# Two-layer trunk: attention, gated linear attention, two MLPs and norms

A Trainium2 kernel in Tile, and a series of changes to it. Each change is traced through the code, then its result is given.

The kernel runs an attention layer and a gated linear attention layer, each followed by an MLP, on 1024 rows of width 1024. Float32 operands of the dense products are split into a rounded high part and a remainder, and `mm3` adds three products in a PSUM bank that the vector engine then empties. Tiles come from rings shared by tag, such as `k4` with 25 slots and `ps` with 8 banks. Work is placed by hand: `at` and `advance` run callbacks on a clock, `later` and `tick` run delayed stages, and `steps` holds work woven between products. `Weights` loads raw weight tiles, splits them ahead of use up to `W.limit` outstanding pairs, and hands them out through `W.take`.

## The inputs

The reference program's inputs, by name, type and shape:

~~~text
x: float32 [1, 1024, 1024]
norm_mix_w: float32 [2, 1024]
norm_mlp_w: float32 [2, 1024]
final_norm_w: float32 [1024]
attn_w_in: float32 [1, 1024, 9216]
attn_w_out: float32 [1, 1024, 1024]
gla_w_in: float32 [1, 1024, 3088]
gla_w_gate_up: float32 [1, 16, 512]
gla_b_gate: float32 [1, 512]
gla_norm_w: float32 [1, 256]
gla_w_out: float32 [1, 1024, 1024]
mlp_w_up: float32 [2, 1024, 4096]
mlp_w_down: float32 [2, 4096, 1024]
~~~

## The kernel

This version passes the check below. Parts that the changes do not touch are left out, as marked.

~~~python
import math
from collections import deque
from contextlib import ExitStack
import concourse.bass as bass
import concourse.tile as tile
from concourse import mybir
from concourse._compat import with_exitstack
F32 = mybir.dt.float32
F32R = mybir.dt.float32r
BF16 = mybir.dt.bfloat16
U32 = mybir.dt.uint32
AF = mybir.ActivationFunctionType
OP = mybir.AluOpType
AX = mybir.AxisListType
PSUM = bass.MemoryType.PSUM
DRAM = bass.MemoryType.DRAM
P = 128
D = 1024
S = 1024
NB = S // P
KT = D // P
HEADS = 8
HD = 128
AW = HEADS * HD
NG = 3
FF = 4096
EPS = 1e-5
GH = 4
DK = 128
DV = 256
RANK = 16
CH = 64
GNORM = 16.0
NEG = -1e30
RAW = 4
@with_exitstack
def hybrid_trunk(ctx, tc, x, norm_mix, norm_mlp, norm_fin, a_in, a_out, g_in, g_up, g_b, g_nw,
# ... lines 38 to 40 left out
    cst = ctx.enter_context(tc.tile_pool(name="cst", bufs=1))
    wk = ctx.enter_context(tc.tile_pool(name="wk", bufs=1))
    psp = ctx.enter_context(tc.tile_pool(name="psp", bufs=8, space=PSUM))
    drp = ctx.enter_context(tc.tile_pool(name="drp", bufs=1, space=DRAM))
    ctx.enter_context(tc.manual_schedule())
    def h8(shape, dt, name):
        return wk.tile(shape, dt, name=name, tag="h8", bufs=12)
    def k4(shape, dt, name):
        return wk.tile(shape, dt, name=name, tag="k4", bufs=25)
    def t2(shape, dt, name):
        return wk.tile(shape, dt, name=name, tag="t2", bufs=8)
    def r6(shape, name):
        return wk.tile(shape, F32, name=name, tag="r6", bufs=1)
    def sm(shape, name):
        return wk.tile(shape, F32, name=name, tag="sm", bufs=19)
    def bank(name):
        return psp.tile([P, 512], F32, name=name, tag="ps", bufs=8)
# ... lines 58 to 60 left out
    steps = deque()
    def later(n, fn):
        timed.append((now[0] + n, fn))
    def run_due():
# ... lines 65 to 70 left out
    def tick():
        now[0] += 1
        run_due()
        for _ in range(rate[0]):
            if steps:
                steps.popleft()()
        W.pump()
    def faster(n):
        rate[0] = n
# ... lines 80 to 88 left out
    class Weights:
        def __init__(self):
# ... lines 91 to 95 left out
            self.freed = 0
            self.limit = 5
            self.second = dve
            self.parts = {}
            self.raws = {}
        def add(self, src, by=None):
            self.slots.append(src)
            self.by.append(by)
        def dma(self):
            n = self.ndma
            if n < len(self.slots):
                self.ndma += 1
                src = self.slots[n]
                self.raws[n] = k4([P] + list(src.shape[1:]), F32, "raw")
                sp.dma_start(self.raws[n], src)
        def prep(self, eng=dve):
            n = self.nprep
            while self.ndma <= n:
                self.dma()
            src = self.raws.pop(n)
            self.nprep += 1
            if src.shape[-1] == RANK:
                both = self.both = k4([P, KT, 6 * RANK], F32R, "wboth")
                hi, lo = both[:, :, :RANK], both[:, :, RANK:2 * RANK]
            else:
                hi = k4(list(src.shape), F32R, "whi")
                lo = k4(list(src.shape), F32R, "wlo")
            by = self.by[n]
            if by is None:
                act.activation(hi, src, AF.Copy)
                eng.tensor_tensor(lo, src, hi.bitcast(F32), op=OP.subtract)
            else:
                act.activation(hi, src, AF.Copy, scale=by)
                eng.scalar_tensor_tensor(lo, src, by, hi.bitcast(F32), op0=OP.mult, op1=OP.subtract)
            if src.shape[-1] == RANK:
                for i in range(1, 3):
                    act.activation(both[:, :, 2 * RANK * i:2 * RANK * i + 2 * RANK], both[:, :, :2 * RANK], AF.Copy)
            self.parts[n] = (hi, lo)
        def pump(self):
            while self.ndma < min(self.nprep + RAW, len(self.slots)):
                self.dma()
            n = min(2, len(self.slots) - self.nprep, self.limit - self.nprep + self.freed)
            if n == 2:
                self.prep(dve)
            if n > 0:
                self.prep(self.second)
        def take(self, n):
            while self.nprep < self.used + n:
                self.prep(dve)
            got = [self.parts.pop(i) for i in range(self.used, self.used + n)]
            self.used += n
            return got
        def free(self, n):
            self.freed += n
    W = Weights()
    def cols(w, c0, n, k0=0, nk=KT):
        return w.rearrange("(kt p) c -> p kt c", p=P)[:, k0:k0 + nk, c0:c0 + n]
    def add_two(w, c0, c1):
        W.add(cols(w, c0, 128))
        W.add(cols(w, c1, 128))
    def add_rows(w, k0, by=None):
        for k in range(2):
            W.add(w[P * (k0 + k):P * (k0 + k + 1), :], by and by(k0 + k))
    a_in, a_out, g_in, g_out = a_in[0], a_out[0], g_in[0], g_out[0]
    def plan_gla():
        W.add(cols(g_in, 3072, RANK))
        for h in range(GH):
            add_two(g_in, 512 + DK * h, DK * h)
        for k in range(0, KT, 2):
            add_rows(g_out, k, lambda kt: gnw[:, kt % 2:kt % 2 + 1])
    ident = cst.tile([P, P], F32, name="ident")
    masks = cst.tile([P, 384], F32, name="masks")
# ... lines 168 to 171 left out
    def mm3(ps, sh, sl, mh, ml, start, stop):
        pe.matmul(ps, sh, mh, start=start, stop=False)
        pe.matmul(ps, sh, ml, start=False, stop=False)
        pe.matmul(ps, sl, mh, start=False, stop=stop)
    def split(hi, lo, src, on_act=True):
        if on_act:
# ... lines 178 to 199 left out
        return rstd_of(ss, n, 1.0 / D)
    def norm_scale(rows, wbc, order=(0, 512), step=512, y=None):
        y = row_rstd(rows) if y is None else y
        xn = [k4([P, D], F32, "xn") for _ in rows]
        for c in order:
            sl = slice(c, c + step)
            for i, r in enumerate(rows):
                dve.scalar_tensor_tensor(xn[i][:, sl], r[:, sl], y[:, i:i + 1], wbc[:, sl], op0=OP.mult, op1=OP.mult)
        return xn
    def transpose_pair(src, hi, lo):
        ps = bank("pT").rearrange("p (k t) -> p k t", k=2)
        for k in range(2):
            for i in range(2):
                pe.transpose(ps[:, k, 128 * i:128 * i + 128], src(k, i), ident)
        split(hi, lo, ps)
    def dense_T(w, hT, half, done, more=None, first=None):
        ps = bank("pd")
        for kt in range(KT):
            a, b = hT[half][kt // 4].parts(kt % 4)
            mm3(ps, w[0][:, kt, :], w[1][:, kt, :], a, b, kt == 0, kt == KT - 1)
            if kt == 3:
                tick()
            if more and kt == 1 and steps:
                steps.popleft()()
            if more and kt == 5:
                more()
            if first and kt == 2:
                first()
        done(ps)
        tick()
    class Split:
        def __init__(self, hi, lo):
            self.hi, self.lo = hi, lo
        @staticmethod
        def at(tiles, k):
            n = 4 // len(tiles)
            return tiles[k // n][:, k % n, :]
        def parts(self, k):
            return self.at(self.hi, k), self.at(self.lo, k)
    def pieces(c, *sets):
        n = max(len(s) for s in sets)
        sl = slice(256 * c, 256 * c + 256)
        for j in range(n):
            yield tuple(s[j][:, :, sl] if len(s) == n else s[0][:, 2 * j:2 * j + 2, sl] for s in sets)
    class Halves:
        def __init__(self, xs, wbc, up, spill):
# ... lines 246 to 253 left out
        def norm(self, p, order=(0, 512), step=512):
            self.xn[p] = norm_scale([self.xs[p][:, 0, :], self.xs[p][:, 1, :]], self.wbc, order, step,
                                    self.y.pop(p, None))
            if self.spill is not None:
                sp.dma_start(self.spill[256 * p:256 * p + 256, :].rearrange("(i p) d -> p i d", p=P), self.xs[p])
        def turn(self, p, pairs=(0, 2, 1, 3)):
            if p % 2 == 0 and (p // 2, 0) not in self.a:
                for k in range(2):
                    self.a[p // 2, k] = self.one("a", F32)
            xn = self.xn[p]
            for kp in pairs:
                ps = bank("pT").rearrange("p (k t) -> p k t", k=2)
                for k in range(2):
                    for i in range(2):
                        c = 256 * kp + 128 * k
                        pe.transpose(ps[:, k, 128 * i:128 * i + 128], xn[i][:, c:c + 128], ident)
                dst = self.a[p // 2, kp // 2][0]
                act.activation(dst[:, 2 * (kp % 2):2 * (kp % 2) + 2, 256 * (p % 2):256 * (p % 2) + 256], ps, AF.Copy)
        def split(self, name, src, c, hi, lo):
            h = self.up.h
            if name not in h:
                h[name] = Split(hi(name + "h", F32R), lo(name + "l", F32R))
            s = h[name]
# ... lines 277 to 283 left out
        def cut(self, name, c):
            a = self.a
            src = {"a11": a.get((0, 0)), "a12": a.get((0, 1)), "a22": a.get((1, 1)),
                   "s1": getattr(self, "s1", None), "s2": getattr(self, "s2", None),
                   "s3": a.get((0, 0)), "s4": a.get((0, 1)), "a21": a.get((1, 0))}[name]
            small = name in ("s2", "s3", "s4")
            self.split(name, src, c, self.two if small and self.up.small else self.one, self.two if small else self.one)
# ... lines 291 to 304 left out
        def middle(self, tb):
            if tb == 3:
                self.turn(0)
            elif tb == 4:
                self.split("a11", self.a[0, 0], 0, self.one, self.one)
                self.split("a12", self.a[0, 1], 0, self.one, self.one)
            elif tb == 5:
                self.turn(1)
            elif tb == 6:
                self.split("a11", self.a[0, 0], 1, self.one, self.one)
                self.split("a12", self.a[0, 1], 1, self.one, self.one)
            elif tb == 7:
                self.turn(2)
        def after(self, tb):
            up = self.up
# ... lines 320 to 335 left out
            elif tb == 5:
                up.stage(0, 2)
        def finish(self):
            up, a = self.up, self.a
            P1, P2, P6, P5, P7, P4, P3 = range(7)
# ... lines 341 to 416 left out
    NP = FF // 256
    ORDER = ("a12", "a11", "s1", "s2", "s4", "s3", "a22")
    KEEP = ("a11", "a12", "a22", "s1", "s2", "s3", "s4")
    class Up:
        OPERANDS = ("a11", "a12", "s2", "s1", "s3", "a22", "s4")
# ... lines 422 to 427 left out
        def load(self, p):
            if p < NP:
                self.raw[p] = [k4([P, 4, 256], F32, "raw") for _ in range(2)]
                for k in range(2):
                    sp.dma_start(self.raw[p][k], cols(self.w, 256 * p, 256, 4 * k, 4))
# ... lines 433 to 446 left out
        def cut(self, hi, lo, src):
            act.activation(hi, src, AF.Copy)
            self.remain(lambda: dve.tensor_tensor(lo, src, hi.bitcast(F32), op=OP.subtract))
# ... lines 450 to 512 left out
        def square(self, r):
            act.activation(r, r, AF.Relu)
            act.activation(r, r, AF.Square)
        def done(self, p, s):
            st = self.st[p]
            if s == 0:
# ... lines 519 to 555 left out
        def store(self, p, i, t):
            sp.dma_start(acts[p // 2][i:i + t.shape[1], p % 2].rearrange("i p c -> p i c"), t)
        def sums(self, p):
            st = self.st.pop(p)
            c11, c12, rb = st["c11"], st["c12"], st["rb"]
            s = k4([P, 2, 512], F32, "s12")
            dve.tensor_tensor(s[:, 0, :], rb[:, 0, :], rb[:, 1, :], op=OP.add)
            dve.tensor_tensor(s[:, 1, :], s[:, 0, :], c11, op=OP.subtract)
            self.store(p, 3, s)
            u = k4([P, 2, 512], F32, "s34")
            dve.tensor_tensor(u[:, 0, :], c11, rb[:, 0, :], op=OP.subtract)
            dve.tensor_tensor(u[:, 1, :], c12, s[:, 1, :], op=OP.subtract)
            self.store(p, 5, u)
# ... lines 569 to 631 left out
    og = [drp.tile([S, NG, HD + 2], F32, name=f"og{h}") for h in range(HEADS)]
    oscr = drp.tile([S, D], F32, name="oscr")
    xscr = drp.tile([S, D], F32, name="xscr")
    xmid = drp.tile([S, D], F32, name="xmid")
    acts = [drp.tile([7, 2, P, 512], F32, name=f"acts{m}") for m in range(8)]
    vscr = drp.tile([S, NG, AW], F32, name="vscr")
    gvscr = drp.tile([S, D], F32, name="gvscr")
    ggscr = drp.tile([S, D], F32, name="ggscr")
    class Values:
        STEPS = 14 * NG
        small = False
        BLOCKS = ((1, 0), (0, 0), (0, 1), (1, 1), (1, 1), None, (1, 0))
# ... lines 644 to 649 left out
        def load(self, n):
            if n >= self.STEPS:
                return
            g, q, m = self.place(n)
            if q == 5:
                return
            k, c = self.BLOCKS[q]
            if q in (1, 2):
                t = self.kept[g, q, m] = k4([P, 2, 512], F32, "kept")
            else:
                t = self.raw[n] = k4([P, 2, 512], F32, "raw")
            w, c0 = self.source(g)
            sp.dma_start(t, cols(w, c0 + 512 * c, 512, 4 * k + 2 * m, 2))
        def source(self, g):
            return a_in, g * 3 * AW + 2 * AW
        def prep(self, n):
            if n < self.STEPS:
                self.rounded(n)
                self.remain(n)
# ... lines 669 to 728 left out
        def made(self, c, g, rows, cols):
            sp.dma_start(vscr[rows, g, cols], c)
        def sums(self, n):
            g, q, m = self.place(n)
            if q == 0 and g and m == 0:
                for t in range(4):
                    self.add("c21", "B", t, g - 1)
            for t in (2 * m, 2 * m + 1):
                if q == 1:
                    self.copy("c11", "B", t, g)
                elif q == 2:
                    self.add("c11", "A", t, g)
                elif q == 3:
                    self.copy("c22", "B", t, g)
                elif q == 4:
                    self.copy("c12", "A", t, g)
                elif q == 5:
                    self.add("c12", "B", t, g)
                elif q == 6:
                    self.copy("c21", "A", t, g)
                    self.add("c22", "A", t, g)
# ... lines 750 to 754 left out
    class Mixed(Values):
        STEPS = 28
# ... lines 757 to 798 left out
    def at(t, fn, rank=5):
        agenda.setdefault(t, []).append((rank, fn))
    def advance():
        clock[0] += 1
        for _, fn in sorted(agenda.pop(clock[0], []), key=lambda e: e[0]):
            fn()
# ... lines 805 to 823 left out
    class Attention:
# ... lines 825 to 834 left out
        def soft(self, j):
# ... lines 836 to 848 left out
            self.st[j] = tile_, self.row
        def turn(self, j):
            tile_, row = self.st[j]
            pt = tile_[:, 0, :].rearrange("p (i k) -> p i k", i=2)
            ps = bank("pP")
            n = 0
            for i in range(2):
                for s in range(keys_of(self.g, 2 * j + i)[1]):
                    pe.transpose(ps[:, 128 * n:128 * n + 128], pt[:, i, 128 * s:128 * s + 128], ident)
                    n += 1
            act.activation(tile_[:, 1, :128 * n], ps[:, :128 * n], AF.Copy)
        def values(self, j):
# ... lines 861 to 872 left out
            if j % 2:
# ... lines 874 to 881 left out
                else:
                    sp.dma_start(to.rearrange("(p r) c -> p r c", r=8)[:, 2 * j - 2:2 * j + 2, :], row)
        def plan(self, c, points, turn, values):
            def get():
                self.v = load_values(self.g, self.h)
# ... lines 887 to 893 left out
    class Heads(Up):
        SLOTS = (0, 1, 3, 2, 6, 4, 5)
# ... lines 896 to 902 left out
        def load(self, p):
            if p < self.count:
                h, g = divmod(p, NG)
                self.raw[p] = [k4([P, 4, 256], F32, "raw") for _ in range(2)]
                for k in range(2):
                    for b in range(2):
                        sp.dma_start(self.raw[p][k][:, :, 128 * b:128 * b + 128],
                                     self.w[:, 4 * k:4 * k + 4, 3 * g + b, HD * h:HD * h + HD])
        def column(self, p, b, half, bank_, e):
# ... lines 912 to 916 left out
            sp.dma_start(w[64:128, :], c[0:64, :])
            def turn():
                sl = slice(512 * half, 512 * half + 512)
                if (p, b) not in self.dst:
                    self.dst[p, b] = k4([P, S], F32, ("qT", "kT")[b])
                dst = self.dst[p, b]
                dve.tensor_tensor(w, w, ctab[:, 1, sl], op=OP.mult)
                dve.tensor_tensor(c, c, ctab[:, 0, sl], op=OP.mult)
                if g == 0:
                    dve.tensor_tensor(dst[:, sl], c, w, op=OP.add)
                else:
                    r = 4 if g == 1 else 8
                    n = 512 // r
                    o = dst.rearrange("p (r m) -> p r m", r=r)[:, :, n * half:n * half + n]
                    dve.tensor_tensor(o, c.rearrange("p (m r) -> p r m", r=r),
                                       w.rearrange("p (m r) -> p r m", r=r), op=OP.add)
            at(clock[0] + (3 if p == self.count - 1 and half else 4), turn, 6)
        def remain(self, fn):
            if self.behind:
                at(clock[0] + 1, fn, 8)
            else:
                fn()
        behind = False
        def plan(self, p):
            c = 14 * p
# ... lines 942 to 963 left out
        def run_head(self, p):
# ... lines 965 to 967 left out
            for s in self.SLOTS:
                for half in range(2):
                    self.product(p, s, range(2 * half, 2 * half + 2))
                    advance()
        POINTS = (8, 8, 12, 12), (12, 12, 16, 16), (16, 16, 18, 18)
        SINGLE = (8, 10, 12, 14), (12, 14, 16, 18), (14, 16, 18, 20)
# ... lines 974 to 1006 left out
    def merge(rows, d, e, z):
# ... lines 1008 to 1011 left out
        return merge_join(rows, dve)
    def merges(h, done):
        rows, part = {}, {}
        def load(half):
            rows[half] = merge_load(h, half)
        def start(half):
            part[half] = merge_weights(rows[half])
        def finish(half):
            done(h, half, merge(rows.pop(half), *part.pop(half)))
        return load, start, finish
    oT1 = {}
    def second(n, kp):
        if (n, kp) not in oT1:
            oT1[n, kp] = (k4([P, 2, 512], F32R, "o1h"), k4([P, 2, 512], F32R, "o1l"))
        return oT1[n, kp]
# ... lines 1027 to 1030 left out
    def t_head(h, half, o):
        kp, k = divmod(h - 4, 2)
        hi, lo = second(half, kp)
        ps = bank("pT")
        for b in range(4):
            pe.transpose(ps[:, 128 * b:128 * b + 128], o[:, b, :], ident)
        split(hi[:, k, :], lo[:, k, :], ps)
    reached = set()
    def merged(h, half, o):
        if h < HEADS - 1:
            sp.dma_start(oscr[512 * half:512 * half + 512, HD * h:HD * h + HD].rearrange("(b p) c -> p b c", p=P), o)
        else:
            def last():
                t_head(h, half, o)
                reached.add((0, half))
            at(clock[0] + 7, last)
    def ahead_h8(pairs):
        t = h8([P, 4, 512], F32, "ol")
        sp.dma_start(t, oscr[512 * pairs:512 * pairs + 512, 0:512].rearrange("(b p) c -> p b c", p=P))
        return [t[:, 0:2, :], t[:, 2:4, :]]
    def ahead_k4(p):
        t = k4([P, 2, 512], F32, "ol")
        sp.dma_start(t, oscr[256 * p:256 * p + 256, 0:512].rearrange("(b p) c -> p b c", p=P))
        return t
    def plan_merges(h, c):
        rows, part = {}, {}
        def load(half):
            rows[half] = merge_load(h, half)
        def weigh(half):
            part[half] = merge_weights(rows[half])
        def join(half):
# ... lines 1062 to 1074 left out
    vals = Values()
    for p in range(NB // 2):
        t = h8([P, 2, D], F32, "x0")
        for i in range(2):
# ... lines 1079 to 1088 left out
    vals.rounded(0)
    hs.turn(0, (2, 3))
    vals.remain(0)
    hs.cut("a12", 0)
    hs.turn(0, (0, 1))
    vals.prep(1)
    hs.cut("a11", 0)
# ... lines 1096 to 1100 left out
    hs.norm(2)
    hs.turn(1)
    vals.product(3, [0, 1])
    hs.cut("a12", 1)
    hs.cut("a11", 1)
    vals.load(4)
    vals.load(5)
    hs.turn(2)
    hs.sum1(0)
    vals.total(4)
# ... lines 1111 to 1115 left out
    vals.rounded(4)
    hs.turn(3)
    vals.remain(4)
    vals.product(2, [2, 3])
    vals.total(5)
    vals.sums(2)
    hs.sum1(1)
    hs.cut("s1", 1)
    vals.sums(3)
    vals.rounded(5)
    vals.product(3, [2, 3])
# ... lines 1127 to 1134 left out
    hs.cut("s2", 1)
    vals.sums(4)
    vals.sums(5)
    vals.remain(6)
    vals.load(8)
# ... lines 1140 to 1147 left out
    for n in range(6, 8):
        vals.sums(n)
        vals.load(n + 4)
        vals.product(n)
# ... lines 1152 to 1159 left out
    for n in range(8, vals.STEPS):
# ... lines 1161 to 1170 left out
        if n == vals.STEPS - 1:
            heads.stage(0, 2)
            heads.stage(0, 3)
        vals.sums(n)
        vals.prep(n + 2)
        vals.load(n + 5)
# ... lines 1177 to 1179 left out
    class Turned:
# ... lines 1181 to 1184 left out
        def load_x(self, tb):
            if tb < NB and tb not in self.loaded:
                self.loaded.add(tb)
                while len(self.xs) < 4:
                    self.xs.append(h8([P, 2, D], F32, "xs"))
                sp.dma_start(self.xs[tb // 2][:, tb % 2, :], self.src_x[128 * tb:128 * tb + 128, :])
        def turn(self, p):
            if self.n == p < 4:
                self.n += 1
                t = self.o[p]
                for kp in range(2):
                    transpose_pair(lambda k, i: t[:, i, 256 * kp + 128 * k:256 * kp + 128 * k + 128],
                                   self.t[0][kp][:, :, 256 * p:256 * p + 256], self.t[1][kp][:, :, 256 * p:256 * p + 256])
    ol = []
    turned = Turned(ol, x[0])
    for p in range(heads.count):
        h, g = divmod(p, NG)
        if g == 1 and h:
            plan_merges(h - 1, 14 * p)
        if p == heads.count - 1:
            for k in range(0, KT, 2):
                add_rows(a_out, k)
            c = 14 * p
            at(c + 1, lambda: (W.dma(), W.dma()), 0)
            at(c + 2, lambda: (W.dma(), W.dma()), 0)
            at(c + 3, lambda: ol.extend(ahead_h8(0)), 0)
            for t in (5, 6, 7, 8):
                at(c + t, lambda: W.prep(dve), 7)
            at(c + 8, lambda: turned.turn(0), 7)
            at(c + 9, lambda: (turned.load_x(0), turned.load_x(1)))
            at(c + 11, lambda: turned.turn(1), 7)
            at(c + 17, lambda: ol.extend(ahead_h8(1)), 9)
        heads.run_head(p)
    def drain_to(mark):
        while mark not in reached:
            steps.popleft()()
            now[0] += 1
            run_due()
    def tail():
        c = clock[0]
        heads.follow(heads.count - 1, c, ((6, 7, 8, 9), (9, 10, 11, 12), (11, 12, 13, 14)))
        load, start, finish = merges(HEADS - 1, merged)
        rows = {}
        advance()
        def early(half):
            t = rows[half] = h8([P, 4, 512], F32, "ol2")
            sp.dma_start(t[:, :, 0:384], oscr[512 * half:512 * half + 512, 512:896].rearrange("(b p) c -> p b c", p=P))
        at(c + 7, lambda: early(0))
        at(c + 16, lambda: early(1))
        for i, (half, h) in enumerate(((0, 4), (0, 5), (0, 6), (1, 4), (1, 5), (1, 6))):
            at(c + (13 + 3 * i if half == 0 else 21 + i), lambda half=half, h=h: t_head(h, half, rows[half][:, :, HD * (h - 4):HD * (h - 4) + HD]))
        at(c + 15, lambda: (load(0), load(1)), 9)
        at(c + 18, lambda: start(0))
        at(c + 19, lambda: finish(0))
        at(c + 20, lambda: start(1))
        at(c + 21, lambda: finish(1))
        steps.extend([advance] * 42)
    tail()
    def out_proj(layer, wbc_row, o, up):
        oT, xs, load_x = o.t, o.xs, o.load_x
        load_x(0)
        load_x(1)
        rate[0] = 2 - layer
        W.limit = 4
        o.turn(0)
        w = W.take(4)
        def add_block(tb, lhs, w, n, quiet=False, woven=False):
            last = tb == NB - 1 and n == 1
            ps = bank("pd")
            for k in range(4):
                a, b = lhs(k)
                wh, wl = w[k]
                mm3(ps, a, b, wh[:, 512 * n:512 * n + 512], wl[:, 512 * n:512 * n + 512], k == 0, k == 3)
                if last:
                    W.free(1)
                if woven and k % 2:
                    steps.popleft()()
            xx = xs[tb // 2][:, tb % 2, 512 * n:512 * n + 512]
            dve.tensor_tensor(xx, ps, xx, op=OP.add)
            if quiet:
                W.pump()
            else:
                tick()
        for tb in range(NB):
            if tb % 2 == 0:
                o.turn(tb // 2 + 1)
                if layer and tb < 4:
                    o.o.append(ahead_k4(tb // 2 + 2))
            load_x(tb + 2)
            if tb == (NB - 4 if layer else 3):
                W.limit = 6
            if tb == NB - 1:
                W.limit = 8
            for n in range(2):
                add_block(tb, lambda k: tuple(t[k // 2][:, k % 2, 128 * tb:128 * tb + 128] for t in oT), w, n,
                          layer == 0 and tb == NB - 1 and n == 1, layer == 0 and tb + n == 0)
        drain_to((layer, 0))
        W.limit = 5
        w = W.take(4)
        wbc = load_norm_w(wbc_row)
        st = Halves(xs, wbc, up, xmid)
        for tb in range(NB):
            if tb == 2:
                drain_to((layer, 1))
            for n in range(2):
                if n:
                    st.middle(tb)
                add_block(tb, lambda k: tuple(t[:, k % 2, 128 * (tb % 4):128 * (tb % 4) + 128]
                                              for t in oT1[tb // 4, k // 2]), w, n)
            st.after(tb)
        oT1.clear()
        rate[0] = 1
        st.finish()
    class Down:
        def __init__(self, i, next_norm, spill):
# ... lines 1300 to 1310 left out
        def load(self, n):
            if n >= 56:
                return
            q, m = divmod(n, 8)
            if q == 5:
                return
            k, c = ((1, 0), (0, 0), (0, 1), (1, 1), (1, 1), None, (1, 0))[q]
            if q in (1, 2):
                kept = self.br if q == 1 else self.tc
                if m % 2 == 0:
                    kept.append(h8([P, 4, 512], F32, "kept"))
                t = kept[m // 2][:, 2 * (m % 2):2 * (m % 2) + 2, :]
            else:
                t = self.raw[n] = k4([P, 2, 512], F32, "raw")
            sp.dma_start(t, self.w[m, k][:, :, 512 * c:512 * c + 512])
        def prep(self, n):
            if n >= 56:
                return
            q, m = divmod(n, 8)
            kept = lambda x: x[m // 2][:, 2 * (m % 2):2 * (m % 2) + 2, :]
            sub = lambda o, a, b: dve.tensor_tensor(o, a, b, op=OP.subtract)
            if q in (0, 4):
                t = self.raw.pop(n)
            elif q == 1:
                t = kept(self.br)
            elif q == 2:
                t = kept(self.tc)
                sub(t, t, kept(self.br))
            elif q == 3:
                t = kept(self.tc)
                sub(t, self.raw.pop(n), t)
            elif q == 5:
                t = kept(self.br)
                sub(t, kept(self.tc), t)
            else:
                t = self.raw.pop(n)
                sub(t, t, kept(self.tc))
            got = []
            for src in (self.sin.pop(n), t):
                hi, lo = k4([P, 2, 512], F32R, "dh"), k4([P, 2, 512], F32R, "dl")
                split(hi, lo, src)
                got += [hi, lo]
            self.cut[n] = got
        def product(self, n, blocks=range(4)):
            q, m = divmod(n, 8)
            s = "BABABAB"[q]
            fresh = q in (0, 1, 2, 6)
            if fresh and m == 0:
                self.acc[s] = [bank("p" + s) for _ in range(4)]
            sh, sl, th, tl = self.cut[n]
            for k in range(2):
                for t in blocks:
                    c = slice(128 * t, 128 * t + 128)
                    for v, (a, b) in enumerate(((sh, th), (sh, tl), (sl, th))):
                        pe.matmul(self.acc[s][t], a[:, k, c], b[:, k, :], start=fresh and m + k + v == 0,
                                  stop=m == 7 and k == 1 and v == 2, skip_group_check=True)
# ... lines 1367 to 1370 left out
        def load_x(self, p):
            self.xs[p] = h8([P, 2, D], F32, "xs")
            sp.dma_start(self.xs[p], xmid[256 * p:256 * p + 256, :].rearrange("(i p) d -> p i d", p=P))
# ... lines 1374 to 1383 left out
        def run(self):
            ADDS = (None, ("B", 0, 0), ("A", 0, 0), ("B", 1, 1), ("A", 0, 1), ("B", 0, 1), ("A", 1, 0))
# ... lines 1386 to 1402 left out
        def hook(self, n):
            if n == 40:
                self.wbc = load_norm_w(self.next_norm)
            if self.spill is not None:
                if n == 46:
                    self.mixed = Mixed()
# ... lines 1409 to 1412 left out
                elif n >= 52:
                    self.hs.turn(n - 52)
                    for k in range(2):
                        self.mixed.load(2 * (n - 52) + k)
# ... lines 1417 to 1452 left out
        def run_end(self):
            for t in range(4):
                self.product(54, [t])
                self.product(55, [t])
                self.add("B", 1, t, 0)
                if self.spill is not None:
                    self.between(t)
                    continue
# ... lines 1461 to 1487 left out
    gm, bgate = gc[:, 1024:1152].bitcast(U32), gc[:, 1152:1156]
    sp.dma_start(gm, gmask)
    sp.dma_start(bgate, g_b[0].rearrange("(h p) -> p h", p=P))
    for i in range(6):
        sp.dma_start(gup[RANK * i:RANK * i + RANK, :], g_up[0])
    sp.dma_start(gnw, g_nw[0].rearrange("(j p) -> p j", p=P))
    pool.memset(reset, 1.0)
    pool.memset(reset.rearrange("p (c s) -> p c s", s=CH)[:, :, 0:1], 0.0)
    def gla_values():
        hs, m = down.hs, down.mixed
        m.product(0)
        hs.turn(2)
        m.prep(3)
        m.load(4)
        m.product(1, [0, 1])
        m.product(1, [2, 3])
        hs.turn(3)
        m.load(5)
        hs.sum1(0)
        hs.cut("s1", 0)
        m.sums(2)
        m.product(2)
        m.prep(4)
        hs.sum1(1)
        hs.cut("s1", 1)
        m.load(6)
        m.sums(3)
        m.product(3)
        m.prep(5)
        for c in range(2):
            hs.sum2(c)
        hs.cut("s2", 0)
        m.load(7)
        m.total(6)
        for n in range(4, m.STEPS):
            if n != 13:
                m.guard()
                m.close()
            if n != 5:
                m.sums(n)
            if n == 4:
                m.sums(5)
                hs.cut("s2", 1)
            m.prep(n + 2)
            m.load(n + (4 if n < 5 else 5))
            if n == 4:
                m.load(9)
            m.product(n)
            if n == 4:
                hs.sum4()
                hs.cut("s4", 0)
            elif n == 5:
                hs.cut("s4", 1)
                hs.sum3()
                hs.cut("s3", 0)
            elif n == 6:
                hs.cut("s3", 1)
# ... lines 1545 to 1553 left out
            if n == 22:
                plan_gla()
                W.limit = 3
            if n in (20, 21):
                hs.cut("a21", n - 20)
# ... lines 1559 to 1563 left out
    def load_head(scr, h, name):
        t = h8([P, NB, DV], F32, name)
        sp.dma_start(t, scr.rearrange("(b p) c -> p b c", p=P)[:, :, DV * h:DV * h + DV])
        return t
    def gla_unit(h, V, G, q_m, k_m, q_s, kd, dec):
# ... lines 1569 to 1575 left out
        def u_step(b):
            if b == NB - 1:
                return
            ps = bank("pU")[:, :DV]
# ... lines 1580 to 1588 left out
        def o_step(b):
# ... lines 1590 to 1594 left out
            if b:
                pe.matmul(po[i], q_s[:, b, :], st[b], start=True, stop=False)
            pe.matmul(po[i], AM[:, b, :], V[:, b, :], start=b == 0, stop=True)
            act.activation(y[:, i, :], po[i], AF.Square, accum_out=ss[:, i:i + 1])
            if i == 0:
                return
            def scaled():
                r = rstd_of(ss, 2, 1.0 / DV)
                for k in range(2):
                    dve.scalar_tensor_tensor(y[:, k, :], po[k], r[:, k:k + 1], G[:, b - 1 + k, :],
                                             op0=OP.mult, op1=OP.mult)
                if h == GH - 1:
                    head3[b // 2] = y
                else:
                    sp.dma_start(oscr[128 * b - 128:128 * b + 128, DV * h:DV * h + DV].rearrange("(i p) c -> p i c", p=P), y)
            later(1, scaled)
        def start():
            a_step(0)
            a_step(1)
            u_step(0)
        def pair(b):
            for i in range(2):
                o_step(b + i)
            for i in range(2):
                if b + 1 + i < NB:
                    u_step(b + 1 + i)
        def pause():
            pass
        steps.append(start)
        for p in range(NB // 2):
            def s(p=p):
                if h == GH - 1:
                    head2[p] = load_y(p)
                pair(2 * p)
            steps.append(s)
            if p in ((0, 2) if h < GH - 1 else (0,)):
                steps.append(pause)
            elif h == GH - 1 and p < 3:
                steps.append(lambda p=p - 1: t_y(p))
        if h == GH - 1:
            steps.append(lambda: reached.add((1, 0)))
            for p in (2, 3):
                steps.append(pause)
                steps.append(lambda p=p: t_y(p))
            steps.append(lambda: reached.add((1, 1)))
    head2, head3 = {}, {}
    def load_y(p):
# ... lines 1642 to 1649 left out
    def gates(h, half, dec):
# ... lines 1651 to 1656 left out
        def exp(o, t, sign):
            act.activation(o, t, AF.Exp, scale=sign / GNORM)
        def first():
            ps = bank("pg")
            pe.matmul(ps, gu[:, DK * h:DK * h + DK], lrT[:, 512 * half:512 * half + 512], start=True, stop=True)
# ... lines 1662 to 1671 left out
        def third():
# ... lines 1673 to 1681 left out
            dve.tensor_tensor(d[:, 2, :], d[:, 0, :], d[:, 1, :], op=OP.mult)
        first()
        later(2, second)
        later(3, third)
        return eb, es
    ready = {}
    def start_gates(n):
        if n < 2 * GH:
            h, half = divmod(n, 2)
            if half == 0:
                ready[h] = (sm([P, 3, NB], "dec"), {})
            ready[h][1][half] = gates(h, half, ready[h][0])
    def gla_keys(h):
        dec, got = ready[h]
        w = W.take(2)
        q_m = k4([P, NB, P], F32, "q_m")
        k_m = k4([P, NB, P], F32, "k_m")
        q_s = k4([P, NB, P], F32, "q_s")
        kd = k4([P, NB, DK], F32, "kd")
        for half in range(2):
            eb, es = got.pop(half)
            bl = slice(4 * half, 4 * half + 4)
            d = [dec[:, c, bl].unsqueeze(2).to_broadcast([P, 4, CH]) for c in range(2)]
            bs = lambda t: t.rearrange("p (b s) -> p b s", s=P)
            def k_done(ps, bl=bl, eb=eb, es=es, d=d):
                kdT = t2([P, 4, P], F32, "kdT")
                dve.tensor_tensor(k_m[:, bl, :], bs(ps), bs(eb[:, 1, :]), op=OP.mult)
                dve.tensor_tensor(kdT[:, :, :CH], k_m[:, bl, :CH], d[1], op=OP.mult)
                dve.tensor_tensor(kdT[:, :, CH:], bs(ps)[:, :, CH:], bs(es)[:, :, CH:], op=OP.mult)
                def kd_T():
                    pk = bank("pk").rearrange("p (b d) -> p b d", d=DK)
                    for i in range(4):
                        pe.transpose(pk[:, i, :], kdT[:, i, :], ident)
                    act.activation(kd[:, bl, :], pk, AF.Copy)
                later(3 if h + half == 0 else 2, kd_T)
            def q_done(ps, bl=bl, eb=eb, es=es, d=d):
                dve.scalar_tensor_tensor(q_m[:, bl, :], bs(ps), DK ** -0.5, bs(eb[:, 0, :]), op0=OP.mult, op1=OP.mult)
                dve.tensor_tensor(q_s[:, bl, CH:], q_m[:, bl, CH:], d[0], op=OP.mult)
                dve.scalar_tensor_tensor(q_s[:, bl, :CH], bs(ps)[:, :, :CH], DK ** -0.5, bs(es)[:, :, :CH],
                                         op0=OP.mult, op1=OP.mult)
            late = h + half == 0
            if not late:
                start_gates(2 * h + half + 1)
            if h == GH - 1 and half:
                ol.extend(ahead_k4(p) for p in range(2))
            dense_T(w[0], hT, half, k_done, None, late and (lambda: start_gates(1)))
            if h == GH - 1 and half:
                turn1.append(Turned(ol, xscr))
                W.limit = 6
            dense_T(w[1], hT, half, q_done, half and (lambda: [t.turn(0) for t in turn1]))
        W.free(2)
        return q_m, k_m, q_s, kd, dec[:, 2, :]
    ol, turn1 = [], []
    hT = gla_values()
    W.take(1)
    AM = k4([P, NB, P], F32, "AM")
    pool.memset(AM, 0.0)
    lg = h8([P, S + 512], F32R, "lg")
    lrT, gu = lg[:6 * RANK, :S], lg[:6 * RANK, S:]
    mid, last = slice(2 * RANK, 4 * RANK), slice(4 * RANK, 6 * RANK)
    act.activation(gu, gup, AF.Copy)
    dve.tensor_tensor(gu[mid], gup[mid], gu[mid].bitcast(F32), op=OP.subtract)
    for half in range(2):
        ps = bank("pd")
        for kt in range(KT):
            if half and kt == 4:
                start_gates(0)
            for n, t in enumerate(hT[half][kt // 4].parts(kt % 4)):
                pe.matmul(ps[:6 * RANK, :], W.both[:, kt, :], t, start=kt + n == 0, stop=kt + n == KT)
            if kt == 3 + half:
                tick()
        l = lrT[:, 512 * half:512 * half + 512]
        act.activation(l, ps[:6 * RANK, :], AF.Copy)
        dve.tensor_tensor(l[last], ps[last, :], l[last].bitcast(F32), op=OP.subtract)
        tick()
    W.free(1)
    W.limit = 4
    for h in range(GH):
        rows = []
        later(3, lambda: rows.extend((load_head(gvscr, h, "V"), load_head(ggscr, h, "gG"))))
        got = gla_keys(h)
        gla_unit(h, *rows, *got)
    W.limit = 5
    up = Up(1)
    out_proj(1, norm_mlp[1], turn1[0], up)
    mlp(1, up, norm_fin, None)
_INS = ["x", "norm_mix_w", "norm_mlp_w", "final_norm_w", "attn_w_in", "attn_w_out", "gla_w_in",
        "gla_w_gate_up", "gla_b_gate", "gla_norm_w", "gla_w_out", "mlp_w_up", "mlp_w_down"]
def _tables():
    import numpy as np
    inv = (10000.0 ** (-np.arange(0, HD, 2, dtype=np.float64) / HD)).astype(np.float32)
    ang = (np.arange(S, dtype=np.float32)[:, None] * inv[None, :]).astype(np.float32)
    cos, sin = np.cos(ang).T, np.sin(ang).T
    tab = np.empty((P, 2, S), np.float32)
# ... lines 1776 to 1787 left out
def kernel(**inputs):
# ... lines 1789 to 1792 left out
    from concourse.bass_utils import run_bass_kernel_spmd as _run
    nc = _bacc.Bacc("TRN2", target_bir_lowering=False, num_devices=1, dynamic_dma_scratch_size=1024)
    arrays, args = {}, []
    given = [(n, _np.ascontiguousarray(inputs[n])) for n in _INS] + list(_tables().items())
    for name, a in given:
        arrays[f"in_{name}_dram"] = a
        args.append(nc.dram_tensor(f"in_{name}_dram", a.shape, _mybir.dt.from_np(a.dtype), kind="ExternalInput").ap())
    args.append(nc.dram_tensor("out_0_dram", (1, S, D), F32, kind="ExternalOutput").ap())
# ... lines 1801 to 1805 left out
~~~

## The check

Each version is built for the chip and then run in the instruction-level simulator with its race detector on. The run must end, and the outputs must be finite and agree with the reference within bounds. A version can fail by a data race (a PSUM bank conflict among them), a semaphore race, a deadlock, NaN or inf, wrong values, a read of memory that it has not written, or a refusal by the build. The simulator fills memory that was never written with NaN and refuses most reads of bytes that still belong to an earlier tile. Tile gives a tile its slot at its first write; tiles of one tag take their slots in the order in which the code first writes them, while other ready work may be reordered; a deadlock over slots is found when the kernel is built.

## Change 1, to the kernel above

~~~diff
--- before.py
+++ after.py
@@ -1043,7 +1043,7 @@
             def last():
                 t_head(h, half, o)
                 reached.add((0, half))
-            at(clock[0] + 7, last)
+            at(clock[0] + 3, last)
     def ahead_h8(pairs):
         t = h8([P, 4, 512], F32, "ol")
         sp.dma_start(t, oscr[512 * pairs:512 * pairs + 512, 0:512].rearrange("(b p) c -> p b c", p=P))
@@ -1205,10 +1205,9 @@
             for k in range(0, KT, 2):
                 add_rows(a_out, k)
             c = 14 * p
-            at(c + 1, lambda: (W.dma(), W.dma()), 0)
-            at(c + 2, lambda: (W.dma(), W.dma()), 0)
-            at(c + 3, lambda: ol.extend(ahead_h8(0)), 0)
-            for t in (5, 6, 7, 8):
+            at(c + 3, lambda: (ol.extend(ahead_h8(0)), W.dma(), W.dma()), 0)
+            at(c + 4, lambda: (W.dma(), W.dma()), 0)
+            for t in (6, 8, 9, 10):
                 at(c + t, lambda: W.prep(dve), 7)
             at(c + 8, lambda: turned.turn(0), 7)
             at(c + 9, lambda: (turned.load_x(0), turned.load_x(1)))
@@ -1225,7 +1224,8 @@
         heads.follow(heads.count - 1, c, ((6, 7, 8, 9), (9, 10, 11, 12), (11, 12, 13, 14)))
         load, start, finish = merges(HEADS - 1, merged)
         rows = {}
-        advance()
+        for _ in range(3):
+            advance()
         def early(half):
             t = rows[half] = h8([P, 4, 512], F32, "ol2")
             sp.dma_start(t[:, :, 0:384], oscr[512 * half:512 * half + 512, 512:896].rearrange("(b p) c -> p b c", p=P))
@@ -1234,11 +1234,11 @@
         for i, (half, h) in enumerate(((0, 4), (0, 5), (0, 6), (1, 4), (1, 5), (1, 6))):
             at(c + (13 + 3 * i if half == 0 else 21 + i), lambda half=half, h=h: t_head(h, half, rows[half][:, :, HD * (h - 4):HD * (h - 4) + HD]))
         at(c + 15, lambda: (load(0), load(1)), 9)
-        at(c + 18, lambda: start(0))
-        at(c + 19, lambda: finish(0))
-        at(c + 20, lambda: start(1))
-        at(c + 21, lambda: finish(1))
-        steps.extend([advance] * 42)
+        at(c + 20, lambda: start(0))
+        at(c + 21, lambda: finish(0))
+        at(c + 22, lambda: start(1))
+        at(c + 23, lambda: finish(1))
+        steps.extend([advance] * 40)
     tail()
     def out_proj(layer, wbc_row, o, up):
         oT, xs, load_x = o.t, o.xs, o.load_x
@@ -1248,7 +1248,7 @@
         W.limit = 4
         o.turn(0)
         w = W.take(4)
-        def add_block(tb, lhs, w, n, quiet=False, woven=False):
+        def add_block(tb, lhs, w, n, quiet=False):
             last = tb == NB - 1 and n == 1
             ps = bank("pd")
             for k in range(4):
@@ -1257,8 +1257,6 @@
                 mm3(ps, a, b, wh[:, 512 * n:512 * n + 512], wl[:, 512 * n:512 * n + 512], k == 0, k == 3)
                 if last:
                     W.free(1)
-                if woven and k % 2:
-                    steps.popleft()()
             xx = xs[tb // 2][:, tb % 2, 512 * n:512 * n + 512]
             dve.tensor_tensor(xx, ps, xx, op=OP.add)
             if quiet:
@@ -1273,11 +1271,10 @@
             load_x(tb + 2)
             if tb == (NB - 4 if layer else 3):
                 W.limit = 6
-            if tb == NB - 1:
+            if tb == NB - 1 and layer:
                 W.limit = 8
             for n in range(2):
-                add_block(tb, lambda k: tuple(t[k // 2][:, k % 2, 128 * tb:128 * tb + 128] for t in oT), w, n,
-                          layer == 0 and tb == NB - 1 and n == 1, layer == 0 and tb + n == 0)
+                add_block(tb, lambda k: tuple(t[k // 2][:, k % 2, 128 * tb:128 * tb + 128] for t in oT), w, n, layer == 0 and tb == NB - 1 and n == 1)
         drain_to((layer, 0))
         W.limit = 5
         w = W.take(4)
@@ -1744,7 +1741,7 @@
     for half in range(2):
         ps = bank("pd")
         for kt in range(KT):
-            if half and kt == 4:
+            if half and kt == 2:
                 start_gates(0)
             for n, t in enumerate(hT[half][kt // 4].parts(kt % 4)):
                 pe.matmul(ps[:6 * RANK, :], W.both[:, kt, :], t, start=kt + n == 0, stop=kt + n == KT)
~~~

The change retimes the last head's prefetch, `W.prep` and merge callbacks, drops the woven step pops and the layer-0 `W.limit = 8`, and calls `start_gates(0)` at `kt == 2`. Two things are to be checked: whether the reordered `raw`, `whi`, `wlo` and `o1h`/`o1l` tiles each get a `k4` slot without waiting on later work, and whether `steps` reaches both `(0, half)` marks.

In the last head two `W.dma` calls run at `c + 3` and two at `c + 4`; `W.prep` runs at c+6, c+8, c+9 and c+10. From c+3 to c+10 the weights hold 2, 4, 4, 5, 5, 6, 7, 8 slots, against 4, 4, 5, 6, 7, 8, 8, 8 in the kernel above; the `ol` now written ahead of them is `h8`. In `out_proj`, limit 6 gives six pairs and two raws, 14 slots, and with four `o1h`/`o1l` pairs these tiles take 22 of 25. The last two preps follow four `W.free(1)` and the matmuls on those pairs, so any wait is on earlier work.

`tail` advances three times and queues 40 more. `finish(0)` at c+21 puts `last` at c+24, and `finish(1)` at c+23 puts it at c+26, each after its `load` and `start`. The first loop ticks fifteen times at rate 2, reaching c+33, so both marks stand before `drain_to((layer, 0))`.

`start_gates(0)` at `kt == 2` reads the finished half of `lrT`, and three ticks precede `k_done`, so `third`, queued by `later(3, third)`, has run by then.

Verdict: it passes the check.

Result: the version passed the check.

## Change 2, to the kernel above

~~~diff
--- before.py
+++ after.py
@@ -1713,21 +1713,18 @@
                     for i in range(4):
                         pe.transpose(pk[:, i, :], kdT[:, i, :], ident)
                     act.activation(kd[:, bl, :], pk, AF.Copy)
-                later(3 if h + half == 0 else 2, kd_T)
+                later(2, kd_T)
             def q_done(ps, bl=bl, eb=eb, es=es, d=d):
                 dve.scalar_tensor_tensor(q_m[:, bl, :], bs(ps), DK ** -0.5, bs(eb[:, 0, :]), op0=OP.mult, op1=OP.mult)
                 dve.tensor_tensor(q_s[:, bl, CH:], q_m[:, bl, CH:], d[0], op=OP.mult)
                 dve.scalar_tensor_tensor(q_s[:, bl, :CH], bs(ps)[:, :, :CH], DK ** -0.5, bs(es)[:, :, :CH],
                                          op0=OP.mult, op1=OP.mult)
-            late = h + half == 0
-            if not late:
-                start_gates(2 * h + half + 1)
+            start_gates(2 * h + half + 1)
             if h == GH - 1 and half:
                 ol.extend(ahead_k4(p) for p in range(2))
-            dense_T(w[0], hT, half, k_done, None, late and (lambda: start_gates(1)))
+            dense_T(w[0], hT, half, k_done)
             if h == GH - 1 and half:
                 turn1.append(Turned(ol, xscr))
-                W.limit = 6
             dense_T(w[1], hT, half, q_done, half and (lambda: [t.turn(0) for t in turn1]))
         W.free(2)
         return q_m, k_m, q_s, kd, dec[:, 2, :]
~~~

The change issues `start_gates(1)` before the first `dense_T`, runs the first `kd_T` one tick earlier, and drops `W.limit = 6` in `gla_keys`. Two things are to be checked: whether the `t2` and `ps` tiles of `gates` and `kd_T` are first written in an order their slots allow, and whether the later `whi` and `wlo` tiles find free `k4` slots by `W.take(4)`.

Let T be the count when `start_gates(0)` runs. The ticks at `kt == 3 + half` and after the low-rank block give T+2, where `start_gates(1)` now runs, so its `pg` bank is written before the first `pd` of `dense_T`. Its `second` and `third` are due at T+4 and T+5. `k_done` runs at T+3, after the first `third`, and fills both parts of `kdT`, one `t2` tile of eight. `kd_T` is due at T+5, inside the `w[1]` product. The printed requests from the low-rank block on are `pd`, `pd`, `pg`, `pg`, `pd`, `pd`, `pk`: seven of eight banks. The second half's `kd_T` runs at T+9, before `gla_unit` queues its steps.

`W.limit` stays 4. In the last head nine entries of `plan_gla` are used and seven freed, so eleven are prepared, and the four not freed are two head pairs and two output rows, eight slots. `W.take(4)` comes after `W.free(2)` and prepares two more pairs. The head pairs' matmuls are already issued, so their four slots can pass to the four new tiles.

Verdict: it passes the check.

Result: the version passed the check.

## Change 3, on top of change 1

~~~diff
--- before.py
+++ after.py
@@ -1724,7 +1724,6 @@
             dense_T(w[0], hT, half, k_done, None, late and (lambda: start_gates(1)))
             if h == GH - 1 and half:
                 turn1.append(Turned(ol, xscr))
-                W.limit = 6
             dense_T(w[1], hT, half, q_done, half and (lambda: [t.turn(0) for t in turn1]))
         W.free(2)
         return q_m, k_m, q_s, kd, dec[:, 2, :]
@@ -1741,11 +1740,11 @@
     for half in range(2):
         ps = bank("pd")
         for kt in range(KT):
-            if half and kt == 2:
+            if half and kt == 4:
                 start_gates(0)
             for n, t in enumerate(hT[half][kt // 4].parts(kt % 4)):
                 pe.matmul(ps[:6 * RANK, :], W.both[:, kt, :], t, start=kt + n == 0, stop=kt + n == KT)
-            if kt == 3 + half:
+            if kt == 3:
                 tick()
         l = lrT[:, 512 * half:512 * half + 512]
         act.activation(l, ps[:6 * RANK, :], AF.Copy)
~~~

The change drops `W.limit = 6` in `gla_keys`, moves `start_gates(0)` to `kt == 4`, and ticks at `kt == 3` in both halves. Two things are to be checked: whether the `whi` and `wlo` tiles prepared later find free `k4` slots by `W.take(4)`, and whether `second` and `third` of the first `gates` have run before `k_done` reads `eb`, `es` and `dec`.

`W.limit` stays 4 in the last head, where nine entries of `plan_gla` are used and seven freed. Eleven are therefore prepared, and the four not freed are two head pairs and two output rows. `W.take(4)` prepares two more after `W.free(2)`, and the head pairs' matmuls, already issued, release the four `k4` slots needed. That place holds.

In the second low-rank half, `if kt == 3:` ticks one iteration before `start_gates(0)` at `kt == 4`. Let T be the count there; `second` is due at T+2 and `third` at T+3. The tick after the block gives T+1. In `gla_keys(0)`, the first `dense_T` ticks at `kt == 3`, giving T+2, and of these two stages only `second` runs. `done(ps)` then calls `k_done`, and the tick to T+3 comes after it.

`gates` returned `eb` at once, though its last stage, `third`, has yet to run. The first instruction of `k_done` reads `bs(eb[:, 1, :])` before `third` is issued, so it reaches bytes of the slot's earlier tile. On a chip those stale bytes would enter `k_m`.

Verdict: it reads memory that it has not written, or goes out of bounds.

Result: the version read memory that it had not written, or went out of bounds.

~~~text
RuntimeError: Attempt to read data for sbuf tensor eb_14694 (id: 2010) accessed memory that's potentially conflicting with
  - dh_14446 (line 49, id: 1982)
~~~
